# A change to a kernel

A Trainium2 kernel in raw Bass. Each change is traced through the code before it is run; then its result is given, and at the end why.

## The inputs

From the reference program:

~~~python
D_MODEL = 1024
BATCH = 1
SEQ = 128
DEPTH = 2
DEC_BATCH = 1
DEC_SEQ = 256
PAST_LEN = 128
GRID_W = 64
N_MIXERS = 2
EPS = 1e-6
N_MOD = 9
D_FF = 2816
FFN_RES = 0.5
D_RNN = 1280
RG_BLOCKS = 10
RG_BLOCK = D_RNN // RG_BLOCKS
CONV_W = 4
CONV_PAD_L = (CONV_W - 1) // 2
RG_C = 8.0
GLA_HEADS = 4
GLA_QK = D_MODEL // 2
GLA_V = D_MODEL
GLA_DK = GLA_QK // GLA_HEADS
GLA_DV = GLA_V // GLA_HEADS
GLA_RANK = 16
GLA_TAU = 16.0
GLA_CHUNK = 32
GLA_IN = 2 * GLA_QK + 2 * GLA_V + 2 * GLA_RANK
kernel_name = "hybrid_rglru_gla_diffusion_step"
~~~

The reference program's inputs, by name, type and shape:

~~~text
x_prompt: float32 [1, 128, 1024]
x_sample: float32 [1, 256, 1024]
c: float32 [1, 1024]
state_rglru: float32 [1, 1, 2, 1280]
state_gla: float32 [1, 1, 2, 4, 128, 256]
c_ctx: float32 [1024]
ada_w: float32 [2, 1024, 9216]
ada_b: float32 [2, 9216]
norm_g: float32 [2, 3, 1024]
ffn_w_in: float32 [2, 2, 1024, 5632]
ffn_w_out: float32 [2, 2, 2816, 1024]
rg_w_in: float32 [1, 1024, 2560]
rg_conv_w: float32 [1, 4, 1280]
rg_conv_b: float32 [1, 1280]
rg_w_a: float32 [1, 2, 10, 128, 128]
rg_b_a: float32 [1, 2, 1280]
rg_w_i: float32 [1, 2, 10, 128, 128]
rg_b_i: float32 [1, 2, 1280]
rg_lambda: float32 [1, 2, 1280]
rg_w_out: float32 [1, 1280, 1024]
gla_w_in: float32 [1, 1024, 3104]
gla_w_g2: float32 [1, 2, 16, 512]
gla_b_g: float32 [1, 2, 512]
gla_norm: float32 [1, 1024]
gla_w_out: float32 [1, 1024, 1024]
final_norm: float32 [1024]
~~~

## The kernel

This version passes the check below. Parts that the changes do not touch are left out, as marked.

~~~python
from contextlib import ExitStack
import numpy as np
import concourse.bass as bass
from concourse import mybir
F32 = mybir.dt.float32
F32R = mybir.dt.float32r
U8 = mybir.dt.uint8
ACT = mybir.ActivationFunctionType
ALU = mybir.AluOpType
P = 128
D = 1024
DC = D // P
TP, TS = 128, 256
T = TP + TS
GROUPS = [(0, TP, 0), (TP, TS, 1)]
GRID_W = 64
ROWS = TS // GRID_W
EPS = 1e-6
N_MOD = 9
DF = 2816
FC = DF // P
DR = 1280
RC = DR // P
CW = 4
HEADS = 4
DV = 256
RANK = 16
TAU = 16.0
QSCALE = float(P) ** -0.5
NT = T // P
LEVELS = [64, 32, 16, 8, 4, 2, 1]
NLEV = len(LEVELS)
RG_SEQ = [("x", 0), ("x", 1), ("x", 2), ("x", 3), ("x", 4), ("g", 0), ("x", 5), ("b", 0), ("g", 2), ("x", 6),
          ("b", 1), ("g", 3), ("x", 7), ("b", 2), ("g", 4), ("b", 3), ("x", 8), ("b", 4), ("g", 5), ("x", 9),
          ("g", 6), ("b", 5), ("b", 6), ("b", 7), ("g", 7), ("b", 8), ("b", 9), ("g", 8)]
RG_AT = {item: n for n, item in enumerate(RG_SEQ)}
GATE_PAIRS = (0, 8)
GATES_BEFORE = [0, 4, 7, 10, 13, 16, 19, 22, 25, 29]
X_BANK = [0, 1, 2, 3, 0, 1, 0, 1, 0, 1]
X_AFTER_CONV = {4: 1, 5: 2, 6: 5, 7: 6, 8: 7, 9: 8}
B_BANK = [2, 3, 2, 3, 2, 3, 0, 2, 3, 1]
B_AFTER_CONV = {0: 3, 1: 4, 6: 9, 9: 10}
B_AFTER_GELU = {2: 1, 3: 2, 4: 3, 5: 4, 7: 5, 8: 6}
def gates_of(m):
    return (m, m + 1) if m in GATE_PAIRS else (m,)
def block_of(m):
    return RG_AT["g", m] if ("g", m) in RG_AT else RG_AT["g", m - 1]
RING = 4
KH = FC // 2
WMAX = KH * P
PHASES = [("ffn_in0", 2 * FC, DC * P), ("ffn_out0", 2 * DC, WMAX), ("rg", len(RG_SEQ), DC * P),
# ... lines 52 to 56 left out
BASE, WIDTH, COUNT = {}, [], {}
# ... lines 58 to 61 left out
BLOCKS = len(WIDTH)
ADA_PER_LAYER = N_MOD * DC
ADA_START = 2 * DC
ADA_TURNS = (FC - 2) // 4
ADA_TURN = [6, 4, 4]
ADA_LAST = [2, 4, 4]
ADA_IN = [ADA_TURNS * ADA_TURN[f] + ADA_LAST[f] for f in range(3)]
ADA_OUT = 2 * DC
assert ADA_START + sum(ADA_IN) + 3 * ADA_OUT == 2 * ADA_PER_LAYER
ADA_PE = 7
ADA_ORDER = [7, 0, 8, 1, 9, 2, 10, 3, 11, 4, 12, 5, 13, 6, 14, 15]
ADA_RING = 2
SMALL = {}
_at = 0
for _name, _w in [("c", 2 * DC), ("ada_b", 2 * ADA_PER_LAYER), ("norm_g", 6 * DC), ("final_g", DC),
                  ("conv_w", RC * CW), ("conv_b", RC), ("gate_b", 4 * RC), ("lam", 2 * RC), ("h0", 2 * RC),
                  ("gla_b", 2 * HEADS), ("gla_g", DC), ("wz", DC * 2 * RANK), ("ident", P)]:
    SMALL[_name] = (_at, _at + _w)
    _at += _w
SMALL_W = _at
def build(nc, d):
    ctx = ExitStack()
    def sb(name, shape, dt=F32, scope=None):
        return (scope or ctx).enter_context(nc.sbuf_tensor(name, shape, dt))
    def sem(name):
        return ctx.enter_context(nc.semaphore(name))
    with ctx:
# ... lines 89 to 112 left out
        h_hi = sb("h_hi", [P, DC, T], F32R, hbuf_scope)
# ... lines 114 to 147 left out
        y_out = sb("y_out", [P, DC, T], F32, out_scope)
        out_scope.close()
        mask_in = y_out[:, :, :].rearrange("p m t -> p (m t)")[:, 0:NLEV * P]
        sb("span_all", [P, 2 * DC * T + 2 * FC * T], F32, ctx)
        extra = sb("extra", [P, 2 * D], F32, ctx)
# ... lines 153 to 162 left out
        zT = extra[0:2 * RANK, at:at + T]
        masks = sb("masks", [P, NLEV, P], U8, ctx)
        reset = sb("reset", [P, T], F32, ctx)
        WZ = (DC - 1) * 2 * RANK + P
        wz_hi = sb("wz_hi", [P, WZ], F32R, ctx)
        wz_lo = sb("wz_lo", [P, WZ], F32R, ctx)
        bank = [ctx.enter_context(nc.psum_tensor(f"bank{i}", [P, 512], F32)) for i in range(4)]
        wide = ctx.enter_context(nc.psum_tensor("wide", [P, 1024], F32))
        bank += [wide[:, 0:512], wide[:, 512:1024]]
        bank += [ctx.enter_context(nc.psum_tensor(f"bank{i}", [P, 512], F32)) for i in (6, 7)]
# ... lines 173 to 175 left out
        def sm(name):
            a, b = SMALL[name]
            return small[:, a:b]
# ... lines 179 to 187 left out
        gla_g = sm("gla_g")
        wz = small[:, SMALL["wz"][0]:SMALL["wz"][0] + WZ]
        ident = sm("ident")
        s0 = ada_raw[:, :, :].rearrange("p a b -> p (a b)").rearrange("p (h d v) -> p h d v", h=HEADS, d=2)
        small_loaded = sem("small_loaded")
        masks_loaded = sem("masks_loaded")
        masks_made = sem("masks_made")
        wg2_loaded = sem("wg2_loaded")
        x_loaded = [sem(f"x_loaded{m}") for m in range(DC)]
# ... lines 197 to 205 left out
        ada_used = sem("ada_used")
        csil_ready = sem("csil_ready")
        ada_half = sem("ada_half")
        ada_by_dve = sem("ada_by_dve")
# ... lines 210 to 224 left out
        y_ready = sem("y_ready")
# ... lines 226 to 273 left out
        kt_copied = sem("kt_copied")
        u_done = sem("u_done")
        u_copied = sem("u_copied")
        st_ready = sem("st_ready")
        o_done = sem("o_done")
        o_copied = sem("o_copied")
        r_copied = sem("r_copied")
        state_out = sem("state_out")
        osum = sem("osum")
        osum_done = sem("osum_done")
        ostd = sem("ostd")
        osr = sem("osr")
        osg = sem("osg")
        og = sem("og")
        oghi = sem("oghi")
        og_ready = sem("og_ready")
        class Seq:
            def __init__(self, eng, s):
                self.eng, self.s, self.n, self.i, self.per = eng, s, 0, None, 0
            def value(self):
                return self.n if self.i is None else self.i * self.per + self.n
            def mark(self, ins):
                ins.then_inc(self.s, 1)
                self.n += 1
            def wait(self):
                self.eng.wait_ge(self.s, self.value())
            def step(self, ins):
                self.mark(ins)
                self.wait()
        def layer_of(q):
            return q // 3, q % 3
        def col_major(ap, q, n):
            if q == 4 and n == TS:
                return ap.rearrange("p (w r) -> p r w", w=GRID_W)
            return ap
        def row_major(ap, q, n):
            if q == 4 and n == TS:
                return ap.rearrange("p (r w) -> p r w", r=ROWS)
            return ap
        ZZ_AT = [(0, 1, 2, 3), (4, 5), (6, 7), ()]
        zz_tmp = [tmp_a[:, 0, 0:T], tmp_a[:, 1, 0:T], ss[:, :], sq[:, :]]
        V_BANKS = [0, 1, 2, 3, 6, 7]
        TURN_AT, STATE_AT, OUT_AT, SUM_AT = [8, 10, 12, 14], [9, 11, 13, 15], [10, 12, 14], [12, 14]
        score_buf = [tmp_b[:, 0, 0:T], tmp_b[:, 1, 0:T], scores[:, :]]
        osum_ps = bank[1][:, T:T + HEADS * NT]
        diags = [diag[:, :, :]] + [b[:, :].rearrange("p (a b) -> p a b", a=NT) for b in (sq_last, ss, sq)]
        block = ctx.enter_context(nc.Block())
        @block.sync
        def _(sp):
            def load_block(src, i, b):
                s = b % RING
                sp.dma_start(raw[:, s, 0:src.shape[2]],
                             src[bass.ds(RING * i + b, 1)].rearrange("a p k -> p (a k)")).then_inc(w_loaded[s], 16)
            def phase(name, src):
                base = BASE[name]
                start = 0 if base else 1
                with sp.Fori(start, COUNT[name] // RING) as i:
                    for b in range(RING):
                        sp.wait_ge(w_split, RING * i + (base + b - RING + 1))
                        load_block(src, i, b)
            sp.dma_start(small[:, :], d["small"]).then_inc(small_loaded, 16)
            sp.dma_start(extra[:, :], d["c_row"].to_broadcast([P, 2 * D])).then_inc(crow_loaded, 16)
            for s in range(ADA_START // 2):
                sp.dma_start(ada_first[:, 2 * s:2 * s + 2, :],
                             d["ada_w"][2 * s:2 * s + 2].rearrange("a p k -> p a k")
                             ).then_inc(ada_first_loaded[s], 16)
                sp.dma_start(x[:, s, :], d["x"][:, s, :]).then_inc(x_loaded[s], 16)
            for b in range(RING):
                load_block(d["ffn_in"][0], 0, b)
            phase("ffn_in0", d["ffn_in"][0])
            phase("ffn_out0", d["ffn_out"][0])
            for n, (kind, m) in enumerate(RG_SEQ):
                s, g = n % RING, len(gates_of(m))
                sp.wait_ge(w_split, BASE["rg"] + n - RING + 1)
                if kind == "g":
                    sp.dma_start(raw[:, s, 0:g * 4 * P].rearrange("p (a k) -> p a k", a=g),
                                 d["rg_gates"][m:m + g].rearrange("a p k -> p a k")).then_inc(w_loaded[s], 16)
                else:
                    sp.dma_start(raw[:, s, 0:DC * P], d["rg_in"][2 * m + (kind == "b")]).then_inc(w_loaded[s], 16)
            phase("rg_out", d["rg_out"])
            for f in (1, 2):
                phase(f"ffn_in{f}", d["ffn_in"][f])
                phase(f"ffn_out{f}", d["ffn_out"][f])
            for name in ("gla_qk", "gla_v", "gla_r", "gla_out"):
                phase(name, d[name])
                if name == "gla_qk":
                    sp.wait_ge(ada_used, 2 * ADA_PER_LAYER)
                    sp.dma_start(ada_raw[:, :, :].rearrange("p a b -> p (a b)"), d["s0"]).then_inc(s0_loaded, 16)
            phase("ffn_in3", d["ffn_in"][3])
            phase("ffn_out3", d["ffn_out"][3])
            for m in range(DC):
                sp.wait_ge(h_ready, 8 * 6 + m + 1)
                sp.dma_start(d["y"][:, m, :], y_out[:, m, :]).then_inc(out_done, 16)
            sp.wait_ge(out_done, 16 * DC)
            sp.wait_ge(state_out, 16 * (HEADS + 1))
        @block.gpsimd
        def _(pool):
            seq = Seq(pool, pool_seq)
            pool.memset(ones[:, :], 1.0).then_inc(consts, 1)
            pool.memset(eps[:, :], EPS).then_inc(consts, 1)
            pool.memset(reset[:, :], 1.0).then_inc(consts, 1)
            pool.wait_ge(consts, 3)
            pool.memset(reset[:, :].rearrange("p (n t) -> p n t", t=P)[:, :, 0:1], 0.0).then_inc(consts, 1)
            def ada_run(first, n):
                with pool.Fori(0, n // ADA_RING) as i:
                    for b in range(ADA_RING):
                        pool.wait_ge(ada_used, ADA_RING * i + (first + b - ADA_RING + 1))
                        pool.wait_ge(consts, 1)
                        pool.dma_start(ada_raw[:, b, :],
                                       d["ada_w"][bass.ds(ADA_RING * i + (first + b), 1)].rearrange("a p k -> p (a k)")
                                       ).then_inc(ada_loaded[b], 16)
            def ada_load(n):
                pool.wait_ge(ada_used, n - ADA_RING + 1)
                pool.dma_start(ada_raw[:, n % ADA_RING, :], d["ada_w"][n]).then_inc(ada_loaded[n % ADA_RING], 16)
            def low_y(m):
                pool.wait_ge(rg_yhi, m + 1)
                nc.gpsimd.tensor_tensor(y_lo[:, m, :], y32[:, m, :], y_hi[:, m, :].bitcast(F32),
                                        ALU.subtract).then_inc(rg_yready, 1)
            n_ada = ADA_START
            for f in (0, 1, 2):
                ada_run(n_ada, ADA_IN[f])
                n_ada += ADA_IN[f]
                for n in range(n_ada, n_ada + ADA_OUT):
                    ada_load(n)
                n_ada += ADA_OUT
                if f == 0:
                    for m in range(RC):
                        pool.wait_ge(rg_scanned, 2 * m + 2)
                        s = s_slot[m % len(s_slot)]
                        nc.gpsimd.tensor_copy(rg_state[:, 0, m:m + 1], s[:, 0, TP - 1:TP])
                        nc.gpsimd.tensor_copy(rg_state[:, 1, m:m + 1], s[:, 1, 0:1]).then_inc(rg_kept, 1)
                        if m >= 2:
                            low_y(m - 2)
                    for m in (RC - 2, RC - 1):
                        low_y(m)
            def squares(hd):
                pool.wait_ge(o_copied, hd + 1)
                if hd:
                    pool.wait_ge(osum_done, hd)
                nc.gpsimd.tensor_tensor(ss[:, :], qk[:, hd, 0, :], qk[:, hd, 0, :], ALU.mult)
                nc.gpsimd.tensor_tensor(sq[:, :], qk[:, hd, 1, :], qk[:, hd, 1, :], ALU.mult).then_inc(osum, 1)
            for hd in range(HEADS):
# ... lines 416 to 418 left out
                for l, s in enumerate(LEVELS):
                    n = hd * NLEV + l
                    if hd == HEADS - 1 and l == 3:
                        squares(1)
                    if n >= 2:
                        pn = n - 2
                        pool.wait_ge(s_done, pn // NLEV * (NLEV + 1) + pn % NLEV + 2)
                    f, b = (bcum[:, hd, j, :].rearrange("p (n h s) -> p n h s", h=2, s=s) for j in range(2))
                    eq, ek = (ebuf[:, n % 2, j, :].rearrange("p (n h s) -> p n h s", h=2, s=s) for j in range(2))
# ... lines 428 to 437 left out
        def _(pe):
            def tile(out, slot, ks, hi, lo, start, stop, at=0):
                for j, k in enumerate(ks):
                    w = slice((at + j) * P, (at + j + 1) * P)
                    pe.matmul(out, w_hi_sb[:, slot, w], hi[k], start=start and j == 0, stop=False)
                    pe.matmul(out, w_hi_sb[:, slot, w], lo[k], start=False, stop=False)
                    last = pe.matmul(out, w_lo_sb[:, slot, w], hi[k], start=False,
                                     stop=stop and j == len(ks) - 1)
                return last
# ... lines 447 to 449 left out
            def norm_sums(q):
                pe.wait_ge(sq_added, (DC - 2) * (q + 1))
                if q == 0:
                    pe.wait_ge(consts, 1)
                pe.wait_ge(sq_ready, q + 1)
                for t in range(NT):
                    tok = slice(t * P, (t + 1) * P)
                    pe.matmul(sum_ps[:, t:t + 1], ss[:, tok], ones[:, 0:1], start=True, stop=False)
                    last = pe.matmul(sum_ps[:, t:t + 1], sq_last[:, tok], ones[:, 0:1], start=False, stop=True)
                last.then_inc(sum_done, 1)
            def norm(q):
                if q:
                    norm_sums(q)
                pe.wait_ge(diag_ready, q + 1)
                pe.matmul(rinv, ones[:, :], diag[:, :, :].rearrange("p a b -> p (a b)"), start=True,
                          stop=True).then_inc(rinv_ready, 1)
# ... lines 466 to 480 left out
            def one_tile_blocks(name, chunks, ks, hi_ready, ready, n0, early=5):
                base, n = BASE[name], COUNT[name]
                if base:
                    pe.wait_ge(drained, base)
                arriving(base, ks, chunks, hi_ready, ready, n0, early)
                with pe.Fori(1, n // RING) as i:
                    for b in range(RING):
                        pe.wait_ge(drained, RING * i + (base + b - RING + 1))
                        pe.wait_ge(w_split, RING * i + (base + b + 1))
                        tile(bank[b][:, 0:T], b, ks, *chunks, True, True).then_inc(w_used, 1)
            def ffn_out(f):
                base, n = BASE[f"ffn_out{f}"], COUNT[f"ffn_out{f}"]
                with pe.Fori(0, n // RING) as i:
                    for b in range(RING):
                        half, t = b % 2, b // 2
                        if half == 0:
                            pe.wait_ge(drained, RING * i + (base + b - 2))
                        if b == 1:
                            pe.wait_ge(a_ready, FC * (f + 1))
                        pe.wait_ge(w_split, RING * i + (base + b + 1))
                        tile(bank[t][:, 0:T], b, range(KH * half, KH * half + KH), *a_chunks,
                             half == 0, half == 1).then_inc(w_used, 1)
            def ffn(f, q):
                norm(q)
                one_tile_blocks(f"ffn_in{f}", h_chunks, range(DC), hhi_ready, h_ready, DC * q)
                pe.wait_ge(a_ready, FC * f + KH)
                ffn_out(f)
            pe.wait_ge(csil_ready, 1)
            for n, j in enumerate(ADA_ORDER):
                if j < ADA_PE:
# ... lines 511 to 565 left out
            for k in range(DC):
                w = slice(2 * RANK * k, 2 * RANK * k + P)
                pe.matmul(bank[4][:, 0:T], wz_hi[:, w], h_hi[:, k, :], start=k == 0, stop=False)
                pe.matmul(bank[4][:, 0:T], wz_hi[:, w], h_lo[:, k, :], start=False, stop=False)
                last = pe.matmul(bank[4][:, 0:T], wz_lo[:, w], h_hi[:, k, :], start=False, stop=k == DC - 1)
            last.then_inc(z_done, 1)
# ... lines 572 to 601 left out
            def r_block(b):
                n = BASE["gla_r"] + b
                if b < 2:
                    pe.wait_ge(drained, BASE["gla_r"])
                else:
                    pe.wait_ge(r_copied, b - 1)
                pe.wait_ge(w_split, n + 1)
                tile(bank[b % 2][:, 0:T], b % RING, range(DC), *h_chunks, True, True).then_inc(w_used, 1)
            def level(n):
                hd, l = divmod(n, NLEV + 1)
                if n >= 2:
                    pe.wait_ge(s_drained, n - 1)
                else:
                    pe.wait_ge(zz_drained, 2 * HEADS)
                if l:
                    pe.wait_ge(qkt_ready, hd * NLEV + l)
                    e = ebuf[:, (hd * NLEV + l - 1) % 2, :, :]
                else:
                    e = qk[:, hd, :, :]
# ... lines 621 to 624 left out
            def turn_keys(hd):
                pe.wait_ge(kbar_ready, hd + 1)
                if hd:
                    pe.wait_ge(st_ready, hd)
                for j in range(4):
                    last = pe.transpose(bank[2][:, j * P:(j + 1) * P], kbar[:, j, :], ident)
                last.then_inc(kt_done, 1)
            def chunk_states(hd):
                pe.wait_ge(kt_copied, hd + 1)
                if hd:
                    pe.wait_ge(u_copied, hd)
                for j, t in enumerate((0, 0, 1, 2)):
                    last = pe.matmul(bank[3 - j // 2][:, (j % 2) * DV:(j % 2 + 1) * DV], kbar_t[:, j, :],
                                     vt[:, t, hd * DV:(hd + 1) * DV], start=True, stop=True)
                last.then_inc(u_done, 1)
            def outputs(hd):
                pe.wait_ge(st_ready, hd + 1)
                pe.wait_ge(q_ready, hd + 1)
                pe.wait_ge(s_drained, (hd + 1) * (NLEV + 1))
                if hd:
                    pe.wait_ge(o_copied, hd)
# ... lines 646 to 650 left out
                        out = bank[6 + c][:, tok]
                        last = pe.matmul(out, vt[:, t, vc], score_buf[hd % 3][:, tok], start=True, stop=t == 0)
                        if t:
                            stok = slice((t - 1) * P, t * P)
                            sf = s0[:, hd, 0, cs] if t == 1 else mst[:, 0, cs]
                            sbk = s0[:, hd, 1, cs] if t == 2 else mst[:, 1, cs]
                            pe.matmul(out, sf, qfb[:, 0, stok], start=False, stop=False)
                            last = pe.matmul(out, sbk, qfb[:, 1, stok], start=False, stop=True)
                last.then_inc(o_done, 1)
            def output_sums(hd, r_blocks):
                pe.wait_ge(osum, hd + 1)
                pe.wait_ge(r_copied, r_blocks // 2 * 2)
                for t in range(NT):
                    tok = slice(t * P, (t + 1) * P)
                    out = osum_ps[:, hd * NT + t:hd * NT + t + 1]
                    pe.matmul(out, ss[:, tok], ones[:, 0:1], start=True, stop=False)
                    last = pe.matmul(out, sq[:, tok], ones[:, 0:1], start=False, stop=True)
                last.then_inc(osum_done, 1)
            for s in range(2 * DC):
                if s < DC:
                    value_block(s)
                else:
                    r_block(s - DC)
                level(2 * s)
                level(2 * s + 1)
                if s == DC + 1:
                    pe.wait_ge(s0_loaded, 16)
                if s in OUT_AT:
                    outputs(OUT_AT.index(s))
                if s in SUM_AT:
                    output_sums(SUM_AT.index(s), s - DC + 1)
                if s in TURN_AT:
                    turn_keys(TURN_AT.index(s))
                if s in STATE_AT:
                    chunk_states(STATE_AT.index(s))
            outputs(HEADS - 1)
            for hd in range(len(SUM_AT), HEADS):
                output_sums(hd, DC)
            for hd in range(HEADS):
                pe.wait_ge(odiag, hd + 1)
                if hd == 0:
                    pe.wait_ge(o_copied, HEADS)
                    pe.wait_ge(u_copied, HEADS)
                pe.matmul(bank[4 + hd][:, 0:T], ones[:, :], diags[hd].rearrange("p a b -> p (a b)"), start=True,
                          stop=True).then_inc(obc, 1)
            one_tile_blocks("gla_out", h_chunks, range(DC), oghi, og_ready, 0)
            ffn(3, 5)
            norm(6)
        @block.scalar
        def _(act):
            A = nc.scalar.activation
            seq = Seq(act, act_seq)
            def hi_of(n, i=None, per=0):
                s = n % RING
                off = 0 if i is None else i
                act.wait_ge(w_loaded[s], off * 16 + 16 * (n // RING + 1))
                if i is not None or n >= RING:
                    act.wait_ge(w_used, off * RING + (n - RING + 1))
                w = WIDTH[n]
                A(w_hi_sb[:, s, 0:w], raw[:, s, 0:w], ACT.Copy).then_inc(w_hi, 1)
            def ahead(n):
                if n + RING < BLOCKS:
                    hi_of(n + RING)
            def norm_stats(q):
                if q == 0:
                    for m in range(DC - 1):
                        square(0, m)
                    act.wait_ge(x_loaded[DC - 1], 16)
                    act.wait_ge(consts, 2)
                else:
                    act.wait_ge(x_ready, DC * q)
                A(sq_last[:, :], x[:, DC - 1, :], ACT.Square).then_inc(sq_ready, 1)
                nc.scalar.preload_act_table_set("sqrt_and_others")
                if q == 0:
                    for n in range(RING - 1):
                        hi_of(n)
                act.wait_ge(sum_done, q + 1)
                A(rstd[:, 0:NT], sum_ps, ACT.Sqrt, bias=eps[:, :], scale=1.0 / D).then_inc(std_ready, 1)
            def norm_apply(q, tables):
                nc.scalar.preload_act_table_set(tables)
                layer, j = layer_of(q)
                for m in range(DC):
                    act.wait_ge(y_ready, DC * q + m + 1)
                    for t0, n, g in GROUPS:
                        shift = mod[:, layer, 3 * j * DC + m, g:g + 1]
                        last = A(col_major(h_hi[:, m, t0:t0 + n], q, n), row_major(tmp_a[:, m % 2, t0:t0 + n], q, n),
                                 ACT.Identity, bias=shift)
                    last.then_inc(hhi_ready, 1)
            def norm(q, tables):
                norm_stats(q)
                norm_apply(q, tables)
            def ffn_in(f):
                base = BASE[f"ffn_in{f}"]
                def turn(i):
                    off = 0 if i is None else i
                    for p in range(2):
                        pp = FC - 2 + p if i is None else p
                        act.wait_ge(w_used, off * RING + (base + 2 * pp + 1))
                        A(tmp_b[:, p, 0:T], bank[2 * p][:, 0:T], ACT.Silu).then_inc(silu_ready, 1)
                        for b in range(2):
                            if i is None:
                                ahead(base + 2 * pp + b)
                            else:
                                hi_of(base + 2 * p + b + RING, i)
                        act.wait_ge(drained, off * RING + (base + 2 * pp + 2))
                        act.wait_ge(consts, 1)
                        out = a_hi[:, pp, :] if i is None else \
                            a_hi[:, bass.ds(i * 2 + p, 1), :].rearrange("p a t -> p (a t)")
                        A(out, tmp_a[:, p, 0:T], ACT.Copy).then_inc(ahi_ready, 1)
                with act.Fori(0, FC // 2 - 1) as i:
                    turn(i)
                turn(None)
            def square(q, m):
                if q:
                    act.wait_ge(x_ready, DC * (q - 1) + m + 1)
                else:
                    act.wait_ge(x_loaded[m], 16)
                if m == 0:
                    if q:
                        act.wait_ge(sum_done, q)
                    A(ss[:, :], x[:, m, :], ACT.Square).then_inc(sq_made, 1)
                    return
                act.wait_ge(sq_added, (DC - 2) * q + m - 1)
                A(sq[:, :], x[:, m, :], ACT.Square).then_inc(sq_made, 1)
            def only_weights(name, q=None, per=1):
                for b in range(COUNT[name]):
                    ahead(BASE[name] + b)
                    if q and b % per == per - 1 and b // per < DC - 1:
                        square(q, b // per)
            def copy_states(hd):
                act.wait_ge(u_done, hd + 1)
                if hd:
                    act.wait_ge(state_out, 16 * (hd + 1))
                A(pst[:, :, :], bank[3][:, :].rearrange("p (a b) -> p a b", a=2), ACT.Copy).then_inc(u_copied, 1)
                act.wait_ge(u_copied, hd + 1)
                act.dma_start(d["gla_state"][hd], pst[:, :, :]).then_inc(state_out, 16)
            def copy_outputs(hd):
                act.wait_ge(o_done, hd + 1)
                for c in range(2):
                    last = A(qk[:, hd, c, :], bank[6 + c][:, 0:T], ACT.Copy)
                last.then_inc(o_copied, 1)
            act.wait_ge(small_loaded, 16)
            A(csil[:, :, :], csm, ACT.Silu).then_inc(csil_ready, 1)
            act.wait_ge(crow_loaded, 16)
            A(crow, crow, ACT.Silu).then_inc(crow_ready, 1)
            norm_stats(0)
            hi_of(RING - 1)
            A(wz_hi[:, :], wz, ACT.Copy).then_inc(csil_ready, 1)
            act.dma_start(mask_in, d["masks"]).then_inc(masks_loaded, 16)
            act.wait_ge(masks_loaded, 16)
            A(masks[:, :, :], mask_in.rearrange("p (a b) -> p a b", a=NLEV), ACT.Copy).then_inc(masks_made, 1)
            act.wait_ge(masks_made, 1)
            norm_apply(0, "silu_and_others")
            ffn_in(0)
            A(rgc[:, 5, :], lam, ACT.Abs).then_inc(act_seq, 1)
            seq.n += 1
            seq.wait()
            A(rgc[:, 6, :], rgc[:, 5, :], ACT.Exp, scale=-1.0).then_inc(rgc_ready, 1)
            act.wait_ge(rgc_ready, 2)
            A(rgc[:, 8, :], rgc[:, 7, :], ACT.Ln).then_inc(rgc_ready, 1)
            only_weights("ffn_out0", 1, 2)
            norm(1, "exp_and_others")
            base = BASE["rg"]
            act.wait_ge(rgc_ready, 4)
            def centre_tap(m):
                act.wait_ge(w_used, base + RG_AT["x", m] + 1)
                if m >= 4:
                    act.wait_ge(rg_p, m - 3)
                A(xc[:, m % 4, :], bank[X_BANK[m]][:, 0:T], ACT.Identity, bias=conv_b[:, m:m + 1],
                  scale=conv_w[:, m, 1:2]).then_inc(tap_ready, 1)
            def high_xc(m):
                act.wait_ge(conv_done, m + 1)
                if m == 3:
                    act.wait_ge(gate_done, GATES_BEFORE[1])
                elif m > 3:
                    act.wait_ge(w_used, base + block_of(m - 3) + 1)
                A(xc_hi[:, m % 3, :], xc[:, m % 4, :], ACT.Copy).then_inc(xchi_ready, 1)
            def gates(m):
                n = block_of(m)
                a, s = a_slot[m % 4], s_slot[m % 4]
                col = [slice(dr * RC + m, dr * RC + m + 1) for dr in range(2)]
                for dr in range(2):
                    act.wait_ge(gate_done, GATES_BEFORE[m] + dr + 1)
                    A(bank[6 + dr][:, 0:T], bank[6 + dr][:, 0:T], ACT.Tanh, bias=rgc[:, 0, col[dr]],
                      scale=0.5).then_inc(tanh_a, 1)
                for dr in range(2):
                    if dr == 1 and m == gates_of(RG_SEQ[n][1])[-1]:
                        act.wait_ge(w_used, base + n + 1)
                    else:
                        act.wait_ge(gate_done, GATES_BEFORE[m] + 3 + dr)
                    A(bank[4 + dr][:, 0:T], bank[4 + dr][:, 0:T], ACT.Tanh, bias=rgc[:, 1, col[dr]],
                      scale=0.5).then_inc(tanh_i, 1)
                    act.wait_ge(tanh_a, 2 * m + dr + 1)
                    if m >= 4:
                        act.wait_ge(rg_yc, m - 3)
                        act.wait_ge(rg_kept, m - 3)
                    A(a[:, dr, :], bank[6 + dr][:, 0:T], ACT.Exp, bias=rgc[:, 2, col[dr]],
                      scale=rgc[:, 2, col[dr]]).then_inc(gate_read, 1)
                    A(s[:, dr, :], bank[6 + dr][:, 0:T], ACT.Tanh, bias=rgc[:, 4, col[dr]],
                      scale=rgc[:, 4, col[dr]]).then_inc(gate_read, 1)
            def root(m):
                act.wait_ge(gate_read, 4 * m + 4)
                A(s_slot[m % 4], s_slot[m % 4], ACT.Sqrt, scale=0.25).then_inc(rg_root, 1)
            def gelu(m):
                act.wait_ge(w_used, base + RG_AT["b", m] + 1)
                A(gate[:, m, :], bank[B_BANK[m]][:, 0:T], ACT.Gelu_apprx_tanh).then_inc(gelu_ready, 1)
            def high_y(m):
                act.wait_ge(rg_yc, m + 1)
                A(y_hi[:, m, :], y32[:, m, :], ACT.Copy).then_inc(rg_yhi, 1)
            centre_tap(0)
            ahead(base + 0)
            centre_tap(1)
            high_xc(0)
            centre_tap(2)
            ahead(base + 1)
            ahead(base + 2)
            ahead(base + 3)
            centre_tap(3)
            high_xc(1)
            ahead(base + 4)
            gates(0)
# ... lines 872 to 964 left out
            only_weights("rg_out", 2, 1)
            norm(2, "silu_and_others")
            ffn_in(1)
            only_weights("ffn_out1", 3, 2)
            norm(3, "silu_and_others")
            ffn_in(2)
            only_weights("ffn_out2", 4, 2)
# ... lines 972 to 976 left out
            act.wait_ge(z_done, 1)
            A(zT, bank[4][0:2 * RANK, 0:T], ACT.Copy).then_inc(z_copied, 1)
            for b in range(RING, DC):
                n = BASE["gla_qk"] + b
                act.wait_ge(w_used, n + 1)
                act.wait_ge(drained, n)
                A(qk[:, b // 2, b % 2, :], bank[b % RING][:, 0:T], ACT.Copy,
                  scale=1.0 if b % 2 else QSCALE).then_inc(drained, 1)
                ahead(n)
# ... lines 986 to 999 left out
            for s in range(2 * DC):
                for n in (2 * s, 2 * s + 1):
                    hd, l = divmod(n, NLEV + 1)
                    if l:
                        n = hd * NLEV + l - 1
                        act.wait_ge(d_ready, n + 1)
                        e = ebuf[:, n % 2, :, :]
                        A(e, e, ACT.Exp, scale=1.0 / TAU).then_inc(e_ready, 1)
                if s - 1 in TURN_AT:
                    hd = TURN_AT.index(s - 1)
                    act.wait_ge(kt_done, hd + 1)
                    A(kbar_t[:, :, :], bank[2][:, :].rearrange("p (a b) -> p a b", a=4), ACT.Copy
                      ).then_inc(kt_copied, 1)
                    if hd:
# ... lines 1014 to 1033 left out
                if s == DC - 1:
                    act.wait_ge(w_used, BASE["gla_r"])
                    for j in range(3):
                        last = A(vt[:, j // 2, 512 * (j % 2):512 * (j % 2) + 512], bank[V_BANKS[j]][:, :], ACT.Copy)
                    last.then_inc(v_copied, 1)
                if s >= DC:
                    act.wait_ge(w_used, BASE["gla_v"] + s + 1)
                    A(sr[:, s - DC, :], bank[s % 2][:, 0:T], ACT.Copy).then_inc(r_copied, 1)
            copy_states(HEADS - 1)
            act.wait_ge(r_copied, DC)
# ... lines 1044 to 1048 left out
            for m in range(DC):
                act.wait_ge(og, m + 1)
                A(h_hi[:, m, :], sr[:, m, :], ACT.Copy).then_inc(oghi, 1)
            only_weights("gla_out", 5, 1)
            norm(5, "silu_and_others")
            ffn_in(3)
            only_weights("ffn_out3", 6, 2)
            norm_stats(6)
        @block.vector
        def _(dve):
            V = nc.vector
            seq = Seq(dve, dve_seq)
            def lo_of(n, i=None):
                s = n % RING
                off = 0 if i is None else i
                w = WIDTH[n]
                dve.wait_ge(w_hi, off * 2 * RING + (n + 1))
                V.tensor_tensor(w_lo_sb[:, s, 0:w], raw[:, s, 0:w], w_hi_sb[:, s, 0:w].bitcast(F32),
                                ALU.subtract).then_inc(w_split, 1)
            def ahead(n):
                if n + RING < BLOCKS:
                    lo_of(n + RING)
            def take_mods(j0, j1, n, src=None):
                dve.wait_ge(ada_used, n)
                bias = ada_b[:, j0:j1].rearrange("p (j a) -> p j a", a=1).to_broadcast([P, j1 - j0, 2])
                out = mod_all[:, j0:j1, :]
                seq.step(V.tensor_tensor(out, out if src is None else src, bias, ALU.add))
            def ada_block(w, out, n, done, before):
                if before is not None:
                    dve.wait_ge(done, before)
                V.tensor_tensor_reduce(wide[:, :], w, crow[:, 0, :], 1.0, 0.0, ALU.mult, ALU.add,
                                       accum_out=out[:, 0:1]).then_inc(ada_half, 1)
                dve.wait_ge(ada_half, n + 1)
                V.tensor_tensor_reduce(wide[:, :], w, crow[:, 1, :], 1.0, 0.0, ALU.mult, ALU.add,
                                       accum_out=out[:, 1:2]).then_inc(done, 1)
            def ada_at(first, b, i=None, per=0):
                n = first + b
                s = n % ADA_RING
                off = 0 if i is None else per * i
                dve.wait_ge(ada_loaded[s], (0 if i is None else i * (16 * per // ADA_RING))
                            + 16 * ((n - ADA_START) // ADA_RING + 1))
                ada_block(ada_raw[:, s, :], mod_all[:, n, :] if i is None else mod_turn[:, b, :],
                          off + (n - ADA_PE), ada_used, off + n)
            def make_gain(q):
                layer, j = layer_of(q)
                g = norm_g[:, q, :].rearrange("p (k a) -> p k a", a=1).to_broadcast([P, DC, 2])
                seq.step(V.scalar_tensor_tensor(gain[:, q, :, :], mod[:, layer, (3 * j + 1) * DC:(3 * j + 2) * DC, :],
                                                1.0, g, ALU.add, ALU.mult))
            def make_halfgate(f):
                layer, j = f // 2, 2 * (f % 2)
                seq.step(V.tensor_scalar(halfgate[:, f, :, :], mod[:, layer, (3 * j + 2) * DC:(3 * j + 3) * DC, :],
                                         0.5, None, ALU.mult))
            def norm_stats(q):
                dve.wait_ge(std_ready, q + 1)
                seq.step(V.reciprocal(rstd[:, 0:NT], rstd[:, 0:NT]))
                V.tensor_tensor(diag[:, :, :], ident.rearrange("p (a b) -> p a b", a=1).to_broadcast([P, NT, P]),
                                rstd[:, 0:NT].rearrange("p (a b) -> p a b", b=1).to_broadcast([P, NT, P]),
                                ALU.mult).then_inc(diag_ready, 1)
            def norm(q, first=None, n=0):
                norm_stats(q)
                if first is not None:
                    take_mods(first, first + n, first + n)
                if q == 2:
                    make_gain(2)
                if q == 3:
                    make_halfgate(2)
                if q == 4:
                    make_gain(5)
                    make_halfgate(3)
                norm_apply(q)
            def norm_apply(q):
                dve.wait_ge(rinv_ready, q + 1)
                if q == 6:
                    for m in range(DC):
                        V.scalar_tensor_tensor(y_out[:, m, :], x[:, m, :], final_g[:, m:m + 1], rinv,
                                               ALU.mult, ALU.mult).then_inc(h_ready, 1)
                    return
                layer, j = layer_of(q)
                def scaled(m):
                    for t0, n, g in GROUPS:
                        last = V.scalar_tensor_tensor(tmp_a[:, m % 2, t0:t0 + n], x[:, m, t0:t0 + n],
                                                      gain[:, q, m, g:g + 1], rinv[:, t0:t0 + n], ALU.mult, ALU.mult)
                    last.then_inc(y_ready, 1)
                def low(m):
                    dve.wait_ge(hhi_ready, DC * q + m + 1)
                    for t0, n, g in GROUPS:
                        shift = mod[:, layer, 3 * j * DC + m, g:g + 1]
                        last = V.scalar_tensor_tensor(col_major(h_lo[:, m, t0:t0 + n], q, n),
                                                      row_major(tmp_a[:, m % 2, t0:t0 + n], q, n), shift,
                                                      col_major(h_hi[:, m, t0:t0 + n].bitcast(F32), q, n),
                                                      ALU.add, ALU.subtract)
                    last.then_inc(h_ready, 1)
                scaled(0)
                for m in range(DC):
                    if m + 1 < DC:
                        if m:
                            dve.wait_ge(h_ready, DC * q + m)
                        scaled(m + 1)
                    low(m)
            def ffn_in(f, ada=None):
                base = BASE[f"ffn_in{f}"]
                per = ADA_TURN[f] if ada is not None else 0
                split = [per // 4 + (p % 2 == 0 and per % 4 > 0) for p in range(4)]
                def ada_part(i, b):
                    if b == 0:
                        dve.wait_ge(turn_taken, i + ((ADA_TURNS + 1) * f + 1))
                    ada_at(ada, b, i, per)
                    if b == per - 1:
                        dve.wait_ge(ada_used, per * i + (ada + per))
                        V.tensor_copy(mod_all[:, bass.ds(per * i + ada, per), :],
                                      mod_turn[:, 0:per, :]).then_inc(turn_taken, 1)
                def pair(i, p):
                    off = 0 if i is None else i
                    pp = FC - 2 + p if i is None else p
                    two = p % 2
                    def weights(b):
                        if i is None:
                            ahead(base + 2 * pp + b)
                        else:
                            lo_of(base + 2 * p + b + RING, i)
                    weights(0)
                    dve.wait_ge(silu_ready, off * 4 + (FC * f + pp + 1))
                    dve.wait_ge(w_used, off * 2 * RING + (base + 2 * pp + 2))
                    dve.wait_ge(w_split, off * 2 * RING + min(base + 2 * pp + RING + 1, BLOCKS))
                    V.tensor_tensor(tmp_a[:, two, :], tmp_b[:, two, :], bank[2 * two + 1][:, 0:T],
                                    ALU.mult).then_inc(drained, 2)
                    weights(1)
                    if ada is not None:
                        if i is None:
                            ada_at(ada + ADA_TURNS * per, p)
                        else:
                            ada_part(i, sum(split[0:p]))
                    dve.wait_ge(ahi_ready, off * 4 + (FC * f + pp + 1))
                    at = slice(pp, pp + 1) if i is None else bass.ds(i * 4 + p, 1)
                    lo, hi = (b[:, at, :].rearrange("p a t -> p (a t)") for b in (a_lo, a_hi))
                    V.tensor_tensor(lo, tmp_a[:, two, :], hi.bitcast(F32), ALU.subtract).then_inc(a_ready, 1)
                    if ada is not None and i is not None:
                        for b in range(sum(split[0:p]) + 1, sum(split[0:p + 1])):
                            ada_part(i, b)
                if ada is not None:
                    V.sem_inc(turn_taken, 1)
                with dve.Fori(0, ADA_TURNS) as i:
                    for p in range(4):
                        pair(i, p)
                for p in range(2):
                    pair(None, p)
                if ada is not None:
                    for b in range(2, ADA_LAST[f]):
                        ada_at(ada + ADA_TURNS * per, b)
            def add_square(q, m):
                dve.wait_ge(sq_made, (DC - 1) * q + m + 1)
                if m > 1:
                    dve.wait_ge(sq_added, (DC - 2) * q + m - 1)
                V.tensor_tensor(ss[:, :], ss[:, :], sq[:, :], ALU.add).then_inc(sq_added, 1)
            def update_x(m, q, bk, scale_of):
                for t0, n, g in GROUPS:
                    last = V.scalar_tensor_tensor(row_major(x[:, m, t0:t0 + n], q, n),
                                                  col_major(bank[bk][:, t0:t0 + n], q, n), scale_of(m, g),
                                                  row_major(x[:, m, t0:t0 + n], q, n), ALU.mult, ALU.add)
                last.then_inc(x_ready, 1)
# ... lines 1209 to 1226 left out
            def mixer_out(name, layer, q, norm_q, first_bank=0):
                base = BASE[name]
                for b in range(DC):
                    dve.wait_ge(w_used, base + b + 1)
                    update_x(b, q, (first_bank + b) % (RING + first_bank), lambda m, g: mod[:, layer, 5 * DC + m, g:g + 1])
                    n_x[0] += 1
                    dve.wait_ge(x_ready, n_x[0])
                    V.sem_inc(drained, 1)
                    ahead(base + b)
                    if 0 < b < DC - 1:
                        add_square(norm_q, b)
            def rg_constants():
                dve.wait_ge(rgc_ready, 1)
                V.tensor_scalar(rgc[:, 7, :], rgc[:, 6, :], 1.0, None, ALU.add).then_inc(rgc_ready, 1)
                dve.wait_ge(csil_ready, 2)
                seq.step(V.tensor_tensor(wz_lo[:, :], wz, wz_hi[:, :].bitcast(F32), ALU.subtract))
                dve.wait_ge(rgc_ready, 3)
                seq.step(V.tensor_scalar(rgc[:, 9, :], rgc[:, 7, :], -1.0, None, ALU.add))
# ... lines 1245 to 1271 left out
            for b in range(1, RING):
                lo_of(b)
            norm_apply(0)
            n_ada = ADA_START
            ffn_in(0, n_ada)
# ... lines 1277 to 1302 left out
            def low_xc(m):
                dve.wait_ge(xchi_ready, m + 1)
                V.tensor_tensor(xc_lo[:, m % 3, :], xc[:, m % 4, :], xc_hi[:, m % 3, :].bitcast(F32),
                                ALU.subtract).then_inc(xc_ready, 1)
            def gated(m):
                dve.wait_ge(tanh_i, 2 * m + 2)
                if m >= 3:
                    dve.wait_ge(rg_scanned, 2 * m - 4)
                ti = wide[:, :].rearrange("p (a b) -> p a b", a=2)[:, :, 0:T]
                xs = xc[:, m % 4:m % 4 + 1, :].to_broadcast([P, 2, T])
                V.scalar_tensor_tensor(u_slot[m % 3], ti, 1.0, xs, ALU.add, ALU.mult).then_inc(rg_p, 1)
            def coefficient(m):
                s = s_slot[m % 4]
                dve.wait_ge(rg_root, m + 1)
                V.scalar_tensor_tensor(s, a_slot[m % 4], 1.0, s, ALU.add, ALU.mult).then_inc(rg_q, 1)
            def driven(m):
                u = u_slot[m % 3]
                dve.wait_ge(rg_q, m + 1)
                dve.wait_ge(rg_p, m + 1)
                V.tensor_tensor(u, u, s_slot[m % 4], ALU.mult).then_inc(rg_u, 1)
            def from_state(m):
                u, a = u_slot[m % 3], a_slot[m % 4]
                dve.wait_ge(rg_u, m + 1)
                V.scalar_tensor_tensor(u[:, 0, TP:TP + 1], a[:, 0, TP:TP + 1], h0[:, 0, m:m + 1],
                                       u[:, 0, TP:TP + 1], ALU.mult, ALU.add).then_inc(rg_first, 1)
            def cut(m):
                a = a_slot[m % 4].rearrange("p d t -> p (d t)")
                dve.wait_ge(rg_first, m + 1)
                V.memset(a[:, TP:TP + T:T - 1], 0.0).then_inc(rg_cut, 1)
            def scans(m):
                u, a, s = u_slot[m % 3], a_slot[m % 4], s_slot[m % 4]
                dve.wait_ge(rg_cut, m + 1)
                for dr in range(2):
                    t = slice(None, None, -1) if dr else slice(None)
                    V.tensor_tensor_scan(s[:, dr, t], a[:, dr, t], u[:, dr, t], h0[:, 1, m:m + 1] if dr else 0.0,
                                         ALU.mult, ALU.add).then_inc(rg_scanned, 1)
            def both_ways(m):
                s = s_slot[m % 4]
                dve.wait_ge(rg_scanned, 2 * m + 2)
                V.tensor_tensor(a_slot[m % 4][:, 0, :], s[:, 0, :], s[:, 1, :], ALU.add).then_inc(rg_sum, 1)
            def outputs(m):
                dve.wait_ge(rg_sum, m + 1)
                dve.wait_ge(gelu_ready, m + 1)
                V.tensor_tensor(y32[:, m, :], a_slot[m % 4][:, 0, :], gate[:, m, :], ALU.mult).then_inc(rg_yc, 1)
# ... lines 1347 to 1488 left out
            def take_qk(b):
                dve.wait_ge(w_used, BASE["gla_qk"] + b + 1)
                V.tensor_scalar(qk[:, b // 2, b % 2, :], bank[b % RING][:, 0:T], 1.0 if b % 2 else QSCALE, None,
                                ALU.mult).then_inc(drained, 1)
# ... lines 1493 to 1518 left out
            last.then_inc(bl_ready, 1)
            dve.wait_ge(masks_made, 1)
            def merge(n):
                hd, l = divmod(n, NLEV + 1)
                buf = score_buf[hd % 3]
                dve.wait_ge(s_done, n + 1)
# ... lines 1525 to 1529 left out
                else:
                    dve.wait_ge(s_drained, n)
                    mask = masks[:, l - 1:l, :].to_broadcast([P, NT, P])
                    V.copy_predicated(buf.rearrange("p (a b) -> p a b", a=NT), mask,
                                      ps.rearrange("p (a b) -> p a b", a=NT)).then_inc(s_drained, 1)
            def states_before(hd):
                dve.wait_ge(u_done, hd + 1)
                dve.wait_ge(s0_loaded, 16)
                for j in range(2):
                    last = V.scalar_tensor_tensor(mst[:, j, :], s0[:, hd, j, :], ebl[:, hd, j:j + 1],
                                                  bank[2][:, j * DV:(j + 1) * DV], ALU.mult, ALU.add)
                last.then_inc(st_ready, 1)
            for s in range(2 * DC):
                if s - 1 in STATE_AT:
                    states_before(STATE_AT.index(s - 1))
                for n in (2 * s, 2 * s + 1):
                    hd, l = divmod(n, NLEV + 1)
                    if l:
                        k = hd * NLEV + l - 1
                        dve.wait_ge(e_ready, k + 1)
                        e = ebuf[:, k % 2, :, :]
# ... lines 1551 to 1573 left out
            states_before(HEADS - 1)
            merge(4 * (NLEV + 1) - 1)
            dve.wait_ge(osr, 1)
            for m in range(DC):
# ... lines 1578 to 1606 left out
def lay_out(i):
    c_ = np.ascontiguousarray
    def cols(v):
        v = np.asarray(v)
        v = v.reshape(v.shape[:-1] + (v.shape[-1] // P, P))
        return c_(np.moveaxis(v, -1, 0))
    def m_tiles(w, m_first=None):
        k, n = w.shape
        return c_(w.reshape(k // P, P, n // P, P).transpose(2, 1, 0, 3).reshape(n // P, P, k))
# ... lines 1616 to 1646 left out
    t = np.arange(P)
    o["masks"] = c_(np.stack([(t[:, None] ^ t[None, :]) // s == 1 for s in LEVELS], axis=1).astype(np.float32)).reshape(P, NLEV * P)
    wz = w[:, 3072:3072 + 2 * RANK].reshape(DC, P, 2 * RANK).transpose(1, 0, 2)
    parts = {"c": np.stack([cols(i["c_ctx"]), cols(i["c"][0])], axis=-1), "ada_b": cols(i["ada_b"]),
             "norm_g": cols(i["norm_g"]), "final_g": cols(i["final_norm"]),
             "conv_w": np.swapaxes(cols(i["rg_conv_w"][0]), 1, 2), "conv_b": cols(i["rg_conv_b"][0]),
             "gate_b": np.stack([cols(i["rg_b_a"][0]), cols(i["rg_b_i"][0])], axis=1), "lam": cols(i["rg_lambda"][0]),
             "h0": cols(i["state_rglru"][0, 0]), "gla_b": cols(i["gla_b_g"][0]), "gla_g": cols(i["gla_norm"][0]),
             "wz": wz, "ident": np.eye(P, dtype=np.float32)}
    o["small"] = c_(np.concatenate([parts[k].reshape(P, -1) for k in SMALL], axis=1))
    return o
def kernel(**inputs):
# ... lines 1659 to 1662 left out
    d = {k: nc.dram_tensor(f"in_{k}", v.shape, mybir.dt.from_np(v.dtype), kind="ExternalInput").ap()
         for k, v in arrays.items()}
    outs = {"y": (P, DC, T), "rg_state": (P, 2, RC), "gla_state": (HEADS, P, 2, DV)}
    for k, s in outs.items():
        d[k] = nc.dram_tensor(f"out_{k}", s, F32, kind="ExternalOutput").ap()
# ... lines 1668 to 1675 left out
~~~

## The check

Each version is built for the chip and then run in the instruction-level simulator with its race detector on. The run must end, and the outputs must be finite and agree with the reference within bounds. A version can fail by a data race, a semaphore race, a deadlock, NaN or inf, wrong values, a read of memory that it has not written, or a refusal by the build. The simulator fills memory that was never written with NaN and refuses most reads of bytes that still belong to an earlier tile.

## Change 1, to the kernel above

~~~diff
--- before.py
+++ after.py
@@ -340,6 +340,7 @@
                 sp.dma_start(x[:, s, :], d["x"][:, s, :]).then_inc(x_loaded[s], 16)
             for b in range(RING):
                 load_block(d["ffn_in"][0], 0, b)
+            sp.dma_start(mask_in, d["masks"]).then_inc(masks_loaded, 16)
             phase("ffn_in0", d["ffn_in"][0])
             phase("ffn_out0", d["ffn_out"][0])
             for n, (kind, m) in enumerate(RG_SEQ):
@@ -795,12 +796,11 @@
             A(crow, crow, ACT.Silu).then_inc(crow_ready, 1)
             norm_stats(0)
             hi_of(RING - 1)
+            norm_apply(0, "silu_and_others")
             A(wz_hi[:, :], wz, ACT.Copy).then_inc(csil_ready, 1)
-            act.dma_start(mask_in, d["masks"]).then_inc(masks_loaded, 16)
             act.wait_ge(masks_loaded, 16)
             A(masks[:, :, :], mask_in.rearrange("p (a b) -> p a b", a=NLEV), ACT.Copy).then_inc(masks_made, 1)
             act.wait_ge(masks_made, 1)
-            norm_apply(0, "silu_and_others")
             ffn_in(0)
             A(rgc[:, 5, :], lam, ACT.Abs).then_inc(act_seq, 1)
             seq.n += 1
~~~

### Trace

1. Hunks in order.
 - SP: a DMA `mask_in` <- `d["masks"]` is added after the four first `load_block` calls. It raises `masks_loaded` by 16. It touches 7*128 = 896 fp32 per partition, a view of `y_out`.
 - ACT: `norm_apply(0, ...)` moves up to just after `hi_of(RING - 1)`. It touches `h_hi`, `tmp_a`, `y_ready`, `hhi_ready`.
 - ACT: its own mask DMA is removed. The `masks_loaded` wait, the copy into `masks` and the `masks_made` wait now follow `norm_apply(0)`. The `wz_hi` copy and its `csil_ready` increment also come after it.

2. Counts. `masks_loaded` still receives exactly one +16, now from SP, and ACT waits for 16. `masks_made` is raised once. The full 16 means that all the data has landed, so the copy cannot start before this DMA is complete. No semaphore value changes.

3. Does moving the second `csil_ready` increment block anyone? PE waits `csil_ready >= 1`, met by the silu before `norm_stats(0)`. DVE waits `csil_ready >= 2` in `rg_constants`, whose placement is left out. ACT's `norm_apply(0)` needs `y_ready` 1 to 8, from `scaled(m)` in DVE's `norm_apply(0)`. If `rg_constants` ran before that, there would be a cycle, but it also waits for `rgc_ready` 1, which ACT raises after `ffn_in(0)`. It must therefore come later in the passing code. No cycle.

4. Handshake of the norm: DVE `scaled(0)` raises `y_ready` to 1, ACT writes `h_hi` chunk 0 and raises `hhi_ready` to 1, and DVE `low(0)` follows. At m=4 the values are 5 and 5, at m=7 8 and 8. None depends on the masks, so these waits are met.

5. Where does `mask_in` live? It is elements 0 to 895 of `y_out`, which is allocated in `out_scope`. Immediately after `out_scope.close()`, `span_all` is allocated with `2 * DC * T + 2 * FC * T` = 6144 + 16896 = 23040 fp32, exactly the size of h hi/lo plus a hi/lo. So `y_out` shares bytes with something in that span. `h_hi` is in `hbuf_scope`, and no close of that scope is printed between `y_out` and `span_all`. For `span_all` to cover the h buffers, that scope must have closed before `y_out` was allocated. The first-fit place for `y_out` is then the start of the span. Lines 114 to 147, which could hold a different order or padding, are left out.

6. Could `h_hi` be at that start? It is the buffer that stays live under the ffn, rg and gla buffers, so it naturally opens first, at the base. Then `mask_in` covers `h_hi` chunk 0 (0 to 383), chunk 1 (384 to 767) and 128 elements of chunk 2. The old order fits: load, wait `masks_loaded`, copy, wait `masks_made`, and only then `norm_apply(0)` writes `h_hi`.

7. Follow the new order under that placement. SP issues the mask DMA with no wait. ACT's `norm_apply(0)` writes `h_hi[:, 0, ...]` after waiting only on `y_ready`. Neither `masks_loaded` nor any other printed wait orders the DMA's write against ACT's write, nor against the reads of `h_hi` by DVE `low(0)` and by PE. Being queued early does not help: data descriptors complete without order relative to other work, and the Trainium skill's DMA page gives only the completion semaphore as ordering. Afterwards the copy into `masks` would read normalised activations in place of 0/1 masks.

8. Other placements. `ada_first` holds 16 blocks of 1024 fp32 = 64 KiB, and very likely also lies in the span, since raw and split weights take about 66 KiB and the span 90 KiB. SP loads it just before the masks, and PE and DVE read it later. The new DMA waits for none of those readers; the old one at least came after `sum_done >= 1`. An overlap there is also an unordered write. Only a slot in the a buffers clear of `ada_first` would be safe: `ffn_in(0)` still follows `masks_made`, and DVE's write of `a_lo` follows `ahi_ready`.

9. The `wz_hi` move: `wz_hi` is its own allocation in `ctx` and is read after `csil_ready` 2 by DVE and much later by PE. It closes.

10. Weighing: semaphores and progress hold. The moved read of `mask_in` against `h_hi` is the fault that the allocation lines point to. It is met first as an unordered pair of writes, DMA against ACT, or as DMA against readers of `ada_first`. Wrong masks would follow only later. The exact address stays unseen, so some chance of passing remains. The forecast is a data race.

Verdict before the run: it fails with a data race (chance of passing: 27 in 100).

### Result

The version failed with a data race.

~~~text
RaceCondition: Single-core race (core 0)
WRITE(h_hi) without proper synchronization with prior op WRITE(y_out) that updates masks_loaded to 16, but this WRITE only waited on masks_loaded >= 0. The prior op is SDMA packets on HWDGE queue of SP (qSPDynamicHW) engines 0,1,2,3,4,5,6,7,8,9,10,11,12,13,14,15 (#22 on engine 0).
Prior Instruction I-74 :  SP DMACopy out=[dt.float32@y_out_set:[[3072, 128], [1, 896]]] in=[dt.float32@in_masks_set:[[896, 128], [1, 896]]] queue=qSPDynamicHW mode=Copy oob_is_err=True cce_op=AluOpType.bypass single_packet=False ant_dge_precooked=True  update:S[masks_loaded]+=16
Current Instruction I-5096 : ACT Activation wait:S[y_ready]>=1 out=[dt.float32r@h_hi_set:[[3072, 128], [1, 128]]] in=[dt.float32@tmp_a_set:[[768, 128], [1, 128]], dt.float32@mod_all_set:[[288, 128], [1, 1]], 1, 0] func=ActivationFunctionType.Identity 
~~~

## Trying a fix

Step 7 found this: I-74, SP's mask DMA into `y_out` raising `masks_loaded` to 16, is unordered with I-5096, ACT's `h_hi` write after only `y_ready` 1. The moved `norm_apply(0)` is at fault; the mask copy must precede it, while SP keeps the early DMA.

~~~diff
--- before.py
+++ after.py
@@ -797,9 +797,9 @@
             norm_stats(0)
             hi_of(RING - 1)
-            norm_apply(0, "silu_and_others")
-            A(wz_hi[:, :], wz, ACT.Copy).then_inc(csil_ready, 1)
             act.wait_ge(masks_loaded, 16)
             A(masks[:, :, :], mask_in.rearrange("p (a b) -> p a b", a=NLEV), ACT.Copy).then_inc(masks_made, 1)
             act.wait_ge(masks_made, 1)
+            norm_apply(0, "silu_and_others")
+            A(wz_hi[:, :], wz, ACT.Copy).then_inc(csil_ready, 1)
             ffn_in(0)
             A(rgc[:, 5, :], lam, ACT.Abs).then_inc(act_seq, 1)
~~~

Waiting for `masks_loaded` 16 and `masks_made` 1 puts both the DMA write and the mask read before every `h_hi` write. SP's DMA waits on nothing ahead of it, so no cycle appears. The remaining risk is `ada_first` sharing those bytes, but its reads precede `y_ready` 1 and the run passed them without a report. The later `wz_hi` copy still comes before `rgc_ready` 1. A pass is likely. Chance of passing: 90 in 100.

The patched version passed the check.

The patch cures the fault: the run confirms that SP's early mask DMA and the late `wz_hi` copy pass once `norm_apply(0, ...)` follows the mask copy; neither was tested alone, and the patched version was not run on a chip. It gives up running ACT's first norm ahead of the mask wait. The forecast's "its reads precede `y_ready` 1" rests partly on left-out lines, and it would not order those reads against SP's mask DMA, which waits for neither. The pass without a race speaks against an overlap with `ada_first`.

## Why change 1 failed

The deciding rule, that a DMA's data is known to have landed only at its full semaphore count, is in the Trainium skill's page "DMA: Bandwidth & Descriptors". Before the change, the `masks_loaded` wait, the copy into `masks` and the `masks_made` wait all stood before `norm_apply(0, ...)`.

A chip would be harmed too (not run). If the DMA lands late it overwrites `h_hi`; if it lands first, the later copy reads activations from the shared bytes as masks.

The trace in hindsight. The forecast of a data race was right, and step 7 decided it.

Steps 5 and 6 placed `y_out` and `h_hi` at one base by inference, with lines 114 to 147 left out; the message confirms that the bytes overlap but prints no base address. Step 8's `ada_first` overlap was a guess. The patched version still issues the mask DMA from SP without a wait and raises no race, so the checker settles that doubt against it. Step 3 holds, although where `rg_constants` is called is left out.

To carry over. When a staging DMA or its consumer moves past other work, check which buffers share the staging bytes. The first write through the other name must be ordered after both the DMA's completion and the copy that reads the staged data; a wait for the copy is enough where the copy itself waited for the full count.
